# Modulated block: Fourier and mLSTM token mixing, then product-key expert lookup

A Trainium2 kernel in raw Bass, and a series of changes to it. Each change is traced through the code, then its result is given.

The kernel runs one block over 256 tokens on five instruction queues, ordered against each other only by named semaphores. The sync queue streams the first eight chunks of `w_mod` and the chunks of `w_in`, `w_out` and `w_query` through the two buffers `W[0]` and `W[1]`, and the tensor queue's `w_free` count allows each reload. Normalised, modulated tokens are projected, mixed by a Fourier branch and an mLSTM branch, and added back into `B`. The last phase takes 16 groups, eight for each block of 128 tokens, with 16 picks per token in a group: the vector queue picks expert indices, the pool queue gathers rows of `expert_u` into ring slots 4 to 7 and rows of `expert_v` into slots 0 to 3, and `dot` forms the expert scores. The scalar queue turns each weight into a diagonal matrix, the tensor queue accumulates the weighted rows in PSUM, and `u_free` and `pair_free`, which are both first raised by 4, return the slots.

## The inputs

The reference program's inputs, by name, type and shape:

~~~text
x: float32 [1, 256, 2048]
c: float32 [1, 2048]
ctx: float32 [1, 256, 2048]
c_ctx: float32 [2048]
w_mod: float32 [1, 2048, 12288]
b_mod: float32 [1, 12288]
g_norm_mix: float32 [1, 2048]
g_norm_ffn: float32 [1, 2048]
w_in: float32 [1, 2048, 4128]
b_gate: float32 [1, 32]
conv_qk: float32 [1, 3, 3, 1024]
g_fourier: float32 [1, 1024]
g_mlstm: float32 [1, 1024]
w_out: float32 [1, 2048, 2048]
w_query: float32 [1, 2048, 2048]
sub_keys: float32 [1, 8, 2, 128, 128]
expert_u: float32 [1, 16384, 2048]
expert_v: float32 [1, 16384, 2048]
g_final: float32 [2048]
~~~

## The kernel

This version passes the check below. Parts that the changes do not touch are left out, as marked.

~~~python
from contextlib import ExitStack
import numpy as np
import concourse.bass as bass
from concourse import mybir
from concourse.alu_op_type import AluOpType as ALU
F32 = mybir.dt.float32
U32 = mybir.dt.uint32
ACT = mybir.ActivationFunctionType
AX_X = mybir.AxisListType.X
P = 128
D = 2048
KB = D // P
T = 256
TB = T // P
GRID_W = 64
ROWS = T // GRID_W
CH = 512
KH = KB // 2
FW = D // 2
FG = 4
GW = FW // FG
MH = 8
DV = 128
DK = 64
EPS = 1e-6
PH = 8
NK = 128
TOPK = 16
FAR = -1e30
LOWEST = -3e38
FN_BANKS = ((0, 1), (5, 6))
REDUCE_BEHIND = [3, 5, 7, 11, 15, 17, 19, 21, 24, 26]
J0 = 4
PICK_STEPS = 24
C_ID = 0
C_DFT = C_ID + P
C_MASK = C_DFT + 2 * CH
C_IOTA = C_MASK + 2 * P
C_ONE = C_IOTA + 16
C_EPS = C_ONE + 32
C_ZERO = C_EPS + 1
C_ALL = C_ZERO + P + 15
V_C = 0
V_B = 32
V_G = 64
V_CONV = 80
V_ALL = V_CONV + 72
W_IN_CHUNKS = [3, 2, 4, 5, 0, 1, 6, 7]
GATE_ROWS = [0, 64, 32, 96]
NG = 104
MODB = 16
MODB_EARLY, MODB_LATE = 2, 12
def constants():
    c = np.zeros((P, C_ALL), np.float32)
    c[:, C_ID:C_ID + P] = np.eye(P)
    for b in range(2):
        a = 2 * np.pi * ((np.outer(b * P + np.arange(P), np.arange(T))) % T) / T
        c[:, C_DFT + b * CH:C_DFT + b * CH + T] = np.cos(a)
        c[:, C_DFT + b * CH + T:C_DFT + (b + 1) * CH] = np.sin(a)
    s, j = np.meshgrid(np.arange(P), np.arange(P), indexing="ij")
    c[:, C_MASK:C_MASK + P] = np.where(s <= j, 0.0, FAR)
    c[:, C_MASK + P:C_MASK + 2 * P] = np.where(s >= j, 0.0, FAR)
    c[:, C_IOTA:C_IOTA + 16] = np.arange(16)
    c[:, C_ONE:C_ONE + 32] = 1.0
    c[:, C_EPS] = EPS
    return c
def build(nc, x, c, ctx, c_ctx, w_mod, b_mod, g_norm_mix, g_norm_ffn, w_in, b_gate, conv_qk,
          g_fourier, g_mlstm, w_out, w_query, sub_keys, expert_u, expert_v, g_final, consts, out):
    with ExitStack() as stack:
        def sb(name, shape, dt=F32):
            return stack.enter_context(nc.sbuf_tensor(name, shape, dt))
        def sem(name):
            return stack.enter_context(nc.semaphore(name))
        ps = stack.enter_context(nc.psum_tensor("ps", [P, 8, CH], F32))
        ring = sb("ring", [P, 8, D])
        A = sb("A", [P, TB, D])
        B = sb("B", [P, TB, D])
        H = sb("H", [P, KB, CH])
        KT = sb("KT", [P, 4, 2 * T])
        QT = sb("QT", [P, 4, T])
        VX = sb("VX", [P, 4, MH, DV + 1])
        modrow = sb("modrow", [P, D])
        gy = sb("gy", [P, D])
        K = sb("K", [P, C_ALL])
        wg = sb("wg", [P, KB, NG])
        acc = sb("acc", [P, 2, CH])
        qh = sb("qh", [P, 2, 4, T])
        vec = sb("vec", [P, V_ALL])
        shT = sb("shT", [P, 2, KB])
        gT = sb("gT", [P, 2, KB])
        gsb = sb("gsb", [NG, 2 * T])
        t1 = sb("t1", [40, 2 * T])
        t2 = sb("t2", [40, 2 * T])
        negm = sb("negm", [40, T])
        bg = sb("bg", [NG, 1])
        uT = sb("uT", [P, 6, 40])
# ... lines 97 to 106 left out
        W = [ringf[:, i * KH * CH:(i + 1) * KH * CH].rearrange("p (k n) -> p k n", k=KH)
# ... lines 108 to 114 left out
        hm = B[:, 1, :].rearrange("p (b n) -> p b n", b=2)
        pts = Hf[:, 6144:8192].rearrange("p (r b n) -> p r b n", r=2, b=2)
        tmp = ringf[:, 0:4 * D]
        yT = Hf[:, 0:4096].rearrange("p (k t) -> p k t", k=KB)
        ga1, sh2 = Hf[:, 4096:6144], Hf[:, 6144:8192]
        ga2 = KTf[:, 0:D]
        g2 = VXf[:, 0:D]
        h2T = yT
        keys_raw = gy[:].rearrange("p (h n) -> p h n", h=2 * PH)
        keysT = modrow[:].rearrange("p (h n) -> p h n", h=2 * PH)
        sc = Hf[:, 4096:8192]
        xtmp = QTf[:, 0:2 * CH]
        stage = QTf[:, 0:2 * NK]
        cand, work = QTf[:, 256:512], QTf[:, 512:768]
        siu, pos, half = (QTf[:, a:z].bitcast(U32) for a, z in ((768, 800), (800, 816), (816, 832)))
        halff, sv, si = QTf[:, 832:848], QTf[:, 848:880], QTf[:, 880:912]
        top, sel, eflt = QTf[:, 912:928], QTf[:, 928:960], QTf[:, 960:976]
        topd, dots, wgt, act_t, soft = (VXf[:, D + 256 * i:D + 256 * (i + 1)] for i in range(5))
        sums = VXf[:, D + 1280:D + 1296]
        eidx = flat(acc)[:, 0:256].bitcast(U32)
        wgf = flat(wg)
        diag = wgf[:, 0:4 * P].rearrange("p (s n) -> p s n", s=4)
        slot_idx = wgf[:, 4 * P:4 * P + 8].bitcast(U32)
        names = """picked pick_step sums_inv ld_const ld_c ld_rows ld_x ld_ctx ld_wg ld_bg ld_gy ld_bm
        ld_x2 ld_gffn ld_keys ld_gfin wg_zero modrow_zero silu_c vec_psum vec_ready moda_free
        modcol_psum mod_ready ssq std rstd xn_ready xT_psum ht_act ht_dve w_free m_free modb_red
        modb_free proj_free gates_psum abs_ready ln_ready thr_in thr_ready u_ready uT_psum
        uT_ready kconv qconv k_ready q_ready ones_v fn1_done fn1_free fn2_done fn2_free s_done
        diag_in exp_done p_done num_done num_free y_ready yT_psum yT_ready bc_psum bc_free
        g2_ready o_sig hsq out_free x1_ready ssq2 std2 h2_ready h2T_psum h2T_ready keys_psum
        keys_ready q_free score_psum score_ready u_free pair_free dots_ready gelu_done wgt_ready
        diag_ready copied ssq3 std3 final_ready stored dve act""".split()
        S = {n: sem(n) for n in names}
        w_ld = [sem(f"w_ld{i}") for i in range(2)]
        m_ld = [sem(f"m_ld{i}") for i in range(2)]
        u_ld = [sem(f"u_ld{i}") for i in range(4)]
        v_ld = [sem(f"v_ld{i}") for i in range(4)]
        def chain(engine, name):
            count = [0]
            def link(ins):
                count[0] += 1
                ins.then_inc(S[name], 1)
                engine.wait_ge(S[name], count[0])
            return link
        def dve_chain(engine):
            def steps(n):
                count = [0]
                def step(ins):
                    count[0] += 1
                    assert count[0] <= PICK_STEPS
                    ins.then_inc(S["pick_step"], 1)
                    engine.wait_ge(S["pick_step"], n * PICK_STEPS + count[0])
                return step
            return steps
        block = stack.enter_context(nc.Block())
        @block.sync
        def _(sp):
            sp.dma_start(K[:], consts).then_inc(S["ld_const"], 16)
            def load(piece, src, kh, n0):
                sp.dma_start(W[piece % 2], src[kh * KH * P:(kh + 1) * KH * P, n0].rearrange(
                    "(k p) n -> p k n", p=P)).then_inc(w_ld[piece % 2], 16)
            wm, wi = w_mod[0], w_in[0]
            for kh in range(2):
                load(kh, wm, kh, bass.ds(0, CH))
            sp.dma_start(A[:], x[0].rearrange("(b p) d -> p b d", p=P)).then_inc(S["ld_x"], 16)
            sp.dma_start(B[:], ctx[0].rearrange("(b p) d -> p b d", p=P)).then_inc(S["ld_ctx"], 16)
            with sp.Fori(1, 8) as n:
                for kh in range(2):
                    sp.wait_ge(S["w_free"], n * 2 + (kh - 1))
                    load(kh, wm, kh, bass.ds(n * CH, CH))
            for i, n in enumerate(W_IN_CHUNKS):
                for kh in range(2):
                    sp.wait_ge(S["w_free"], 16 + 2 * i + kh - 1)
                    load(kh, wi, kh, bass.ds(n * CH, CH))
            sp.wait_ge(S["y_ready"], 1)
            for base, src in ((32, w_out[0]), (40, w_query[0])):
                with sp.Fori(0, 4) as n:
                    for kh in range(2):
                        sp.wait_ge(S["w_free"], n * 2 + (base + kh - 1))
                        load(kh, src, kh, bass.ds(n * CH, CH))
            for b in range(TB):
                sp.wait_ge(S["final_ready"], b + 1)
                sp.dma_start(out[0, b * P:(b + 1) * P, :], B[:, b, :]).then_inc(S["stored"], 16)
            sp.wait_ge(S["stored"], 16 * TB)
        @block.gpsimd
        def _(pool):
            nc.gpsimd.memset(wg[:], 0.0).then_inc(S["wg_zero"], 1)
            nc.gpsimd.memset(bg[:], 0.0).then_inc(S["wg_zero"], 1)
            nc.gpsimd.memset(modrow[:], 0.0).then_inc(S["modrow_zero"], 1)
            pool.wait_ge(S["wg_zero"], 2)
            gates0 = 8 * CH
            for g, r in enumerate(GATE_ROWS):
                pool.dma_start(wg[:, :, r:r + MH],
                               w_in[0][:, gates0 + g * MH:gates0 + (g + 1) * MH].rearrange(
                                   "(k p) n -> p k n", p=P)).then_inc(S["ld_wg"], 16)
                pool.dma_start(bg[r:r + MH, :], b_gate[0:1, g * MH:(g + 1) * MH].rearrange(
                    "a n -> n a")).then_inc(S["ld_bg"], 16)
            pool.wait_ge(S["modrow_zero"], 1)
            for r in range(4):
                pool.dma_start(modrow[32 * r:32 * r + 1, :], b_mod[0:1, (2 + r) * D:(3 + r) * D]
                               ).then_inc(S["ld_bm"], 16)
            pool.dma_start(gy[:, 0:FW], g_fourier.to_broadcast([P, FW])).then_inc(S["ld_gy"], 16)
            pool.dma_start(gy[:, FW:D], g_mlstm.to_broadcast([P, FW])).then_inc(S["ld_gy"], 16)
            pool.wait_ge(S["w_free"], 11)
            wm = w_mod[0]
            def load(m, kh):
                pool.dma_start(W[2 + kh], wm[kh * KH * P:(kh + 1) * KH * P,
                                             bass.ds(m * CH + 2 * D, CH)].rearrange(
                    "(k p) n -> p k n", p=P)).then_inc(m_ld[kh], 16)
            for kh in range(2):
                load(0, kh)
            def load_from(m0, m1):
                with pool.Fori(m0, m1) as m:
                    for kh in range(2):
                        pool.wait_ge(S["m_free"], m * 2 + (kh - 1))
                        load(m, kh)
            load_from(1, MODB_LATE + 1)
            pool.wait_ge(S["num_done"], 4 * MH)
            pool.dma_start(g2, g_norm_ffn.to_broadcast([P, D])).then_inc(S["ld_gffn"], 16)
            pool.wait_ge(S["y_ready"], 1)
            pool.dma_start(B[:], x[0].rearrange("(b p) d -> p b d", p=P)).then_inc(S["ld_x2"], 16)
            pool.dma_start(keys_raw, sub_keys[0].rearrange("h p n d -> n (h p) d")
                           ).then_inc(S["ld_keys"], 16)
            load_from(MODB_LATE + 1, MODB)
            pool.wait_ge(S["keys_psum"], 16)
            pool.dma_start(gy[:], g_final.rearrange("(a d) -> a d", a=1).to_broadcast([P, D])
                           ).then_inc(S["ld_gfin"], 16)
            def gather(table, slot, rank, index, count, loaded):
                nc.gpsimd.tensor_copy(index, eidx[:, bass.ds(rank, 1)]).then_inc(S["copied"], 1)
                pool.wait_ge(S["copied"], count)
                pool.nop(nofuse=True)
                nc.gpsimd.indirect_dma_start(
                    ring[:, slot, :], None, table, bass.IndirectOffsetOnAxis(ap=index, axis=0)
                ).then_inc(loaded, 16)
            def gather_u(rank, s, count):
                pool.wait_ge(S["u_free"], rank + 1)
                gather(expert_u[0], 4 + s, rank, slot_idx[:, s:s + 1], count, u_ld[s])
            def gather_v(rank, s, count):
                pool.wait_ge(S["pair_free"], rank + 1)
                gather(expert_v[0], s, rank, slot_idx[:, 4 + s:5 + s], count, v_ld[s])
            quads = TOPK // 4
            pool.wait_ge(S["picked"], 1)
            with pool.Fori(0, quads) as q:
                for s in range(4):
                    gather_u(q * 4 + s, s, q * 4 + (s + 1))
            pool.wait_ge(S["w_free"], 48)
            with pool.Fori(1, TB * PH) as g:
                pool.wait_ge(S["picked"], g + 1)
                pool.nop(nofuse=True)
                with pool.Fori(0, quads) as q:
                    for s in range(4):
                        done = g * 32 + q * 8 + (2 * s - 16)
                        gather_u(g * TOPK + q * 4 + s, s, done + 1)
                        gather_v(g * TOPK + q * 4 + (s - TOPK), s, done + 2)
            with pool.Fori(0, quads) as q:
                for s in range(4):
                    last = (TB * PH - 1) * TOPK
                    gather_v(q * 4 + (last + s), s, q * 4 + (2 * last + TOPK + s + 1))
        @block.scalar
        def _(act):
            link = chain(act, "act")
            nc_a = nc.scalar
            def fnet_out(g):
                act.wait_ge(S["fn2_done"], g + 1)
                for b in range(TB):
                    src = ps[:, (2, 7)[g % 2], b * T:(b + 1) * T]
                    nc_a.copy(A[:, b, g * GW:(g + 1) * GW], src)
                    nc_a.activation(tmp[:, (g * 2 + b) * GW:(g * 2 + b + 1) * GW], src, ACT.Square,
                                    accum_out=st[:, 8 + b * FG + g:9 + b * FG + g]
                                    ).then_inc(S["fn2_free"], 1)
            act.dma_start(rows[0:KB, 0:P], c[0].rearrange("(k p) -> k p", p=P)).then_inc(S["ld_c"], 16)
            act.dma_start(rows[KB:2 * KB, 0:P], c_ctx.rearrange("(k p) -> k p", p=P)
                          ).then_inc(S["ld_c"], 16)
            act.dma_start(rows[0:32, P:2 * P], b_mod[0, 0:2 * D].rearrange("(k p) -> k p", p=P)
                          ).then_inc(S["ld_rows"], 16)
            act.dma_start(rows[0:KB, 2 * P:3 * P], g_norm_mix[0].rearrange("(k p) -> k p", p=P)
                          ).then_inc(S["ld_rows"], 16)
            act.dma_start(conv_rows, conv_qk[0].rearrange("a b n -> (a b) n")
                          ).then_inc(S["ld_rows"], 16)
            act.wait_ge(S["ld_c"], 32)
            nc_a.activation(rows[:, 0:P], rows[:, 0:P], ACT.Silu).then_inc(S["silu_c"], 1)
            act.wait_ge(S["ld_const"], 16)
            for i, (tile, loaded) in enumerate(((B, "ld_ctx"), (A, "ld_x"))):
                act.wait_ge(S[loaded], 16)
                for b in range(TB):
                    o = (2 * i + b) * D
                    nc_a.activation(Hf[:, o:o + D], tile[:, b, :], ACT.Square,
                                    accum_out=st[:, 2 * i + b:2 * i + b + 1]).then_inc(S["ssq"], 1)
            act.wait_ge(S["ssq"], 4)
            nc_a.activation(st[:, 4:8], st[:, 0:4], ACT.Sqrt, bias=eps, scale=1.0 / D
                            ).then_inc(S["std"], 1)
            act.wait_ge(S["mod_ready"], 1)
            for k in range(0, KB, 2):
                act.wait_ge(S["xT_psum"], k + 1)
                for side, c_ in ((0, 1), (1, 0)):
                    cols = slice(side * T, (side + 1) * T)
                    ins = nc_a.activation(H[:, k, cols], ps[:, k % 6, cols], ACT.Identity,
                                          bias=shT[:, c_, k:k + 1], scale=gT[:, c_, k:k + 1])
                ins.then_inc(S["ht_act"], 1)
            act.wait_ge(S["ld_bg"], 64)
            act.wait_ge(S["gates_psum"], 1)
            nc_a.activation(gsb[:], ps[0:NG, 0, :], ACT.Identity, bias=bg[:]
                            ).then_inc(S["proj_free"], 1)
            group = 1
            for i, n in enumerate(W_IN_CHUNKS[:4]):
                act.wait_ge(S["w_free"], 16 + 2 * (i + 1))
                for j in range(4):
                    bank = ps[:, group % 7, :]
                    if n == 3:
                        dst, src = kraw[:, j, :], bank
                    elif n == 2:
                        dst, src = qraw[:, j, :], bank[:, 0:T]
                    else:
                        h0 = (n - 4) * 4
                        dst = VX[:, j, h0:h0 + 4, 0:DV]
                        src = bank.rearrange("p (h d) -> p h d", h=4)
                    nc_a.copy(dst, src).then_inc(S["proj_free"], 1)
                    group += 1
                if n == 2:
                    act.wait_ge(S["abs_ready"], 1)
# ... lines 335 to 351 left out
            for h in range(MH):
                if h % 2 == 1:
                    i = 4 + h // 2
                    n = W_IN_CHUNKS[i]
                    act.wait_ge(S["w_free"], 16 + 2 * (i + 1))
                    col = n * CH if n < 2 else FW + (n - 6) * CH
                    for b in range(TB):
# ... lines 359 to 415 left out
            for n in range(4):
                act.wait_ge(S["w_free"], 40 + 2 * (n + 1))
                for i in range(2):
                    nc_a.copy(qh[:, n % 2, 2 * i:2 * i + 2, :],
                              ps[:, 2 * (n % 2) + i, :].rearrange("p (j t) -> p j t", j=2)
                              ).then_inc(S["q_free"], 1)
                for b in range(TB):
                    act.wait_ge(S["score_psum"], TB * n + b + 1)
                    o = b * 2 * PH * NK + n * CH
                    nc_a.copy(sc[:, o:o + CH], ps[:, 4 + 2 * (n % 2) + b, :]
                              ).then_inc(S["score_ready"], 1)
            with act.Fori(0, TB * PH) as g:
                act.wait_ge(S["dots_ready"], g + 1)
                nc_a.activation(soft[:, bass.ds(g * TOPK, TOPK)], topd[:, bass.ds(g * TOPK, TOPK)],
                                ACT.Exp, accum_out=sums[:, bass.ds(g, 1)])
                nc_a.activation(act_t[:, bass.ds(g * TOPK, TOPK)], dots[:, bass.ds(g * TOPK, TOPK)],
                                ACT.Gelu_apprx_tanh).then_inc(S["gelu_done"], 1)
                act.wait_ge(S["wgt_ready"], g + 1)
                for r in range(TOPK):
                    act.wait_ge(S["pair_free"], g * TOPK + (r + 1))
                    nc_a.activation(diag[:, r % 4, :], ident, ACT.Copy,
                                    scale=wgt[:, bass.ds(g * TOPK + r, 1)]
                                    ).then_inc(S["diag_ready"], 1)
            for b in range(TB):
# ... lines 440 to 444 left out
        def _(pe):
            mm, tr = nc.tensor.matmul, nc.tensor.transpose
            pe.wait_ge(S["ld_const"], 16)
            pe.wait_ge(S["silu_c"], 1)
            pe.wait_ge(S["ld_rows"], 48)
            tr(ps[:, 7, V_C:V_C + 32], rows[:, 0:P], ident[0:32, 0:32])
            tr(ps[:, 7, V_B:V_B + 32], rows[:, P:2 * P], ident[0:32, 0:32])
# ... lines 452 to 456 left out
            pe.wait_ge(S["vec_ready"], 1)
            with pe.Fori(0, 4) as n2:
                for par in range(2):
                    pe.wait_ge(S["moda_free"], n2 * 2 + (par + 1))
                    for kh in range(2):
                        pe.wait_ge(w_ld[kh], n2 * 32 + (16 * par + 16))
                        for k in range(KH):
                            kk = kh * KH + k
                            ins = mm(ps[0:2, par, :], vec[:, kk:32:KB], W[kh][:, k, :],
                                     start=kk == 0, stop=kk == KB - 1)
                        ins.then_inc(S["w_free"], 1)
            pe.wait_ge(S["moda_free"], 2 + 8)
            for j in range(2 * KB):
# ... lines 470 to 485 left out
            def reduce_modb(m):
                pe.wait_ge(S["m_free"], 2 * (m + 1))
                if m >= 1:
                    pe.wait_ge(S["modb_free"], m)
                r = 32 * (m // 4)
                mm(ps[r:r + 32, 7, :], ones32, acc[:, m % 2, :], start=True, stop=True
                   ).then_inc(S["modb_red"], 1)
            def project(i, kh, banks):
                n = W_IN_CHUNKS[i]
                pe.wait_ge(w_ld[kh], 16 * (8 + i + 1))
                for j, number in enumerate(banks):
# ... lines 497 to 510 left out
                    if j == len(banks) - 1:
                        ins.then_inc(S["w_free"], 1)
                    if (step := 8 * i + 4 * kh + j) in REDUCE_BEHIND and i < 4:
                        reduce_modb(MODB_EARLY + REDUCE_BEHIND.index(step))
# ... lines 515 to 570 left out
            def positions(g):
                if g >= 2:
                    pe.wait_ge(S["fn1_free"], 2 * (g - 1))
                for b in range(2):
                    for t in range(TB):
                        ins = mm(ps[:, FN_BANKS[g % 2][b], :],
                                 A[:, t, g * GW + b * P:g * GW + (b + 1) * P], dft[:, t, :],
                                 start=t == 0, stop=t == TB - 1)
                ins.then_inc(S["fn1_done"], 1)
            def channels(g):
                pe.wait_ge(S["fn1_free"], 2 * (g + 1))
                if g >= 2:
                    pe.wait_ge(S["fn2_free"], 2 * (g - 1))
                for t in range(TB):
                    for i in range(4):
                        part, b = i // 2, i % 2
                        ins = mm(ps[:, (2, 7)[g % 2], t * T:(t + 1) * T],
                                 pts[:, g % 2, b, part * T + t * P:part * T + (t + 1) * P],
                                 dft[:, b, part * T:(part + 1) * T], start=i == 0, stop=i == 3)
                ins.then_inc(S["fn2_done"], 1)
# ... lines 591 to 607 left out
            def spread(r, n):
                mm(ps[:, 4 + n, :], K[:, C_ID + r:C_ID + r + 1].to_broadcast([P, P]),
                   modrow[:, n * CH:(n + 1) * CH], start=True, stop=True
                   ).then_inc(S["bc_psum"], 1)
# ... lines 612 to 617 left out
            pe.wait_ge(S["yT_ready"], KB)
            with pe.Fori(0, 2) as n2:
                for par in range(2):
                    for b in range(TB):
                        pe.wait_ge(S["out_free"], n2 * 4 + (2 * par + b + 1))
                    for kh in range(2):
                        pe.wait_ge(w_ld[kh], n2 * 32 + 16 * (16 + par + 1))
                        for b in range(TB):
                            for k in range(KH):
                                kk = kh * KH + k
                                ins = mm(ps[:, 2 * par + b, :], yT[:, kk, b * P:(b + 1) * P],
                                         W[kh][:, k, :], start=kk == 0, stop=kk == KB - 1)
                        ins.then_inc(S["w_free"], 1)
                    pe.wait_ge(S["m_free"], n2 * 4 + 2 * (MODB_LATE + par + 1))
                    pe.wait_ge(S["modb_free"], n2 * 2 + (MODB_LATE + par))
# ... lines 633 to 637 left out
            for n in range(4):
                spread(96, n)
            for i in range(2 * PH):
                tr(ps[:, i // 4, (i % 4) * P:(i % 4 + 1) * P], keys_raw[:, i, :], ident
                   ).then_inc(S["keys_psum"], 1)
# ... lines 643 to 653 left out
            for n in range(4):
                if n >= 2:
                    pe.wait_ge(S["q_free"], 2 * (n - 1))
                for kh in range(2):
                    pe.wait_ge(w_ld[kh], 16 * (20 + n + 1))
                    for j in range(4):
                        for k in range(KH):
                            kk = kh * KH + k
                            ins = mm(ps[:, 2 * (n % 2) + j // 2, (j % 2) * T:(j % 2 + 1) * T],
                                     W[kh][:, k, j * P:(j + 1) * P], h2T[:, kk, :],
                                     start=kk == 0 and j % 2 == 0, stop=kk == KB - 1,
                                     skip_group_check=True)
                    ins.then_inc(S["w_free"], 1)
                pe.wait_ge(S["q_free"], 2 * (n + 1))
                for b in range(TB):
                    if n >= 2:
                        pe.wait_ge(S["score_ready"], TB * (n - 2) + b + 1)
                    for i in range(4):
                        ins = mm(ps[:, 4 + 2 * (n % 2) + b, i * P:(i + 1) * P],
                                 qh[:, n % 2, i, b * P:(b + 1) * P], keysT[:, 4 * n + i, :],
                                 start=True, stop=True)
                    ins.then_inc(S["score_psum"], 1)
            pe.wait_ge(S["score_ready"], 8)
            for b in range(TB):
                for n in range(4):
                    ins = mm(ps[:, 4 * b + n, :], zeros, K[:, 0:CH], start=True, stop=True)
                if b == 0:
                    ins.then_inc(S["pair_free"], 4)
                quads = PH * TOPK // 4
                with pe.Fori(b * quads, (b + 1) * quads) as q:
                    for s in range(4):
                        pe.wait_ge(S["diag_ready"], q * 4 + (s + 1))
# ... lines 686 to 692 left out
        def _(dve):
# ... lines 694 to 722 left out
            for n in range(8):
                dve.wait_ge(S["w_free"], 2 * n + 2)
                v.tensor_copy(moda[:, n * CH:(n + 1) * CH], ps[0:2, n % 2, :]
                              ).then_inc(S["moda_free"], 1)
# ... lines 727 to 747 left out
            def modb_out(m):
                dve.wait_ge(S["modb_red"], m + 1)
                r = 32 * (m // 4)
                row = modrow[r:r + 1, (m % 4) * CH:(m % 4 + 1) * CH]
                v.tensor_tensor(row, ps[r:r + 1, 7, :], row, ALU.add).then_inc(S["modb_free"], 1)
            def conv_k(j):
                taps = vec[:, V_CONV + 9 * (4 + j):V_CONV + 9 * (5 + j)]
                link(v.tensor_scalar(KT[:, j, 0:T], kraw[:, j, 0:T], taps[:, 4:5], None, ALU.mult))
                link(v.scalar_tensor_tensor(out=KT[:, j, 1:T], in0=kraw[:, j, 0:T - 1],
                                            scalar=taps[:, 3:4], in1=KT[:, j, 1:T],
                                            op0=ALU.mult, op1=ALU.add))
                link(v.scalar_tensor_tensor(out=KT[:, j, 0:T - 1], in0=kraw[:, j, 1:T],
                                            scalar=taps[:, 5:6], in1=KT[:, j, 0:T - 1],
                                            op0=ALU.mult, op1=ALU.add))
                conv_grid(KT[:, j, T:2 * T], kraw[:, j, T:2 * T], taps, "kconv")
            def conv_grid(dst, src, taps, done):
                link(v.tensor_scalar(dst, src, taps[:, 4:5], None, ALU.mult))
                d = dst.rearrange("p (r w) -> p r w", r=ROWS)
                s = src.rearrange("p (r w) -> p r w", r=ROWS)
                around = [i for i in range(9) if i != 4]
                for i in around:
# ... lines 769 to 775 left out
                    if i == around[-1]:
                        ins.then_inc(S[done], 1)
                    else:
                        link(ins)
            def gates():
                fg = t1
                dve.wait_ge(S["proj_free"], 1)
                link(v.tensor_copy(fg[:], gsb[64:104, :]))
                link(v.scalar_tensor_tensor(out=t2[:], in0=fg[:], scalar=-1.0, in1=fg[:],
                                            op0=ALU.mult, op1=ALU.max))
                v.tensor_scalar(t1[:], fg[:], 0.0, None, ALU.min).then_inc(S["abs_ready"], 1)
# ... lines 787 to 832 left out
            def diagonals(h):
                dve.wait_ge(S["s_done"], h + 1)
                for d in range(2):
                    for b in range(2):
                        w = wexp[:, d, 2 + b, b * P:(b + 1) * P]
                        ins = v.scalar_tensor_tensor(
                            out=w, in0=ps[:, 2, d * T + b * P:d * T + (b + 1) * P],
                            scalar=uT[:, 2 + b, 32 * d + h:32 * d + h + 1],
                            in1=K[:, C_MASK + d * P:C_MASK + (d + 1) * P], op0=ALU.add, op1=ALU.add)
                    ins.then_inc(S["diag_in"], 1)
# ... lines 843 to 856 left out
            def flat2(ap):
                return ap.rearrange("p s j -> p (s j)")
# ... lines 859 to 917 left out
            for n in range(4):
                modb(MODB_LATE + n)
                if n >= 1:
                    modb_out(MODB_LATE + n - 1)
                dve.wait_ge(S["w_free"], 32 + 2 * n + 2)
                for b in range(TB):
                    o = B[:, b, n * CH:(n + 1) * CH]
                    t = xtmp[:, b * CH:(b + 1) * CH]
                    v.tensor_tensor(t, ps[:, 2 * (n % 2) + b, :], ga1[:, n * CH:(n + 1) * CH],
                                    ALU.mult).then_inc(S["out_free"], 1)
                    dve.wait_ge(S["out_free"], 4 + 2 * n + b + 1)
                    v.tensor_tensor(o, o, t, ALU.add).then_inc(S["x1_ready"], 1)
            modb_out(MODB - 1)
            dve.wait_ge(S["std2"], 1)
            link(v.reciprocal(st[:, 4:6], st[:, 2:4]))
            for b in range(TB):
                link(v.scalar_tensor_tensor(out=A[:, b, :], in0=B[:, b, :], scalar=st[:, 4 + b:5 + b],
                                            in1=g2, op0=ALU.mult, op1=ALU.mult))
                v.tensor_tensor(A[:, b, :], A[:, b, :], sh2, ALU.add).then_inc(S["h2_ready"], 1)
            v.memset(small[:, 3:4], 0.0).then_inc(S["u_free"], 4)
            iota = K[:, C_IOTA:C_IOTA + TOPK]
            steps = dve_chain(dve)
            def pick(g, n):
                step = steps(n)
                def top16(values, indices, src, scratch):
                    dve.nop(nofuse=True)
                    step(v.max(values[:, 0:8], src))
                    dve.nop(nofuse=True)
                    v.max_index(indices[:, 0:8], values[:, 0:8], src)
                    step(v.match_replace(scratch, values[:, 0:8], src, LOWEST))
                    dve.nop(nofuse=True)
                    step(v.max(values[:, 8:16], scratch))
                    dve.nop(nofuse=True)
                    return v.max_index(indices[:, 8:16], values[:, 8:16], scratch)
                grid = [P, TOPK, TOPK]
                sq = lambda t: t.rearrange("p (a c) -> p a c", a=TOPK)
                step(v.tensor_copy(stage, sc[:, bass.ds(g * (2 * NK), 2 * NK)]))
                for p_ in range(2):
                    ins = top16(sv[:, 16 * p_:16 * p_ + 16], siu[:, 16 * p_:16 * p_ + 16],
                                stage[:, p_ * NK:(p_ + 1) * NK], work[:, p_ * NK:(p_ + 1) * NK])
                step(ins)
                v.tensor_copy(si, siu)
                step(v.tensor_tensor(sq(cand), sv[:, 0:16].unsqueeze(2).to_broadcast(grid),
                                     sv[:, 16:32].unsqueeze(1).to_broadcast(grid), ALU.add))
                step(top16(top, pos, cand, work))
                for p_ in range(2):
                    op, k = (ALU.logical_shift_right, 4) if p_ == 0 else (ALU.bitwise_and, 15)
                    step(v.tensor_scalar(half, pos, k, None, op))
                    step(v.tensor_copy(halff, half))
                    step(v.tensor_tensor(sq(work), halff.unsqueeze(2).to_broadcast(grid),
                                         iota.unsqueeze(1).to_broadcast(grid), ALU.is_equal))
                    step(v.tensor_tensor(sq(work), sq(work), si[:, 16 * p_:16 * p_ + 16].unsqueeze(1)
                                         .to_broadcast(grid), ALU.mult))
                    step(v.reduce_sum(sel[:, p_ * 16:(p_ + 1) * 16], sq(work), AX_X))
                step(v.scalar_tensor_tensor(out=eflt, in0=sel[:, 0:16], scalar=float(NK),
                                            in1=sel[:, 16:32], op0=ALU.mult, op1=ALU.add))
                v.tensor_tensor(topd[:, bass.ds(g * TOPK, TOPK)], top,
                                top[:, 0:1].to_broadcast([P, TOPK]), ALU.subtract)
                v.tensor_copy(eidx[:, bass.ds(g * TOPK, TOPK)], eflt).then_inc(S["picked"], 1)
                dve.wait_ge(S["picked"], n + 1)
            def dot(g, b):
                for r in range(TOPK):
                    s = r % 4
                    dve.wait_ge(u_ld[s], g * 64 + 16 * (r // 4 + 1))
                    v.scalar_tensor_tensor(
                        out=ring[:, 4 + s, :], in0=ring[:, 4 + s, :], scalar=1.0, in1=A[:, b, :],
                        op0=ALU.mult, op1=ALU.mult,
                        accum_out=dots[:, bass.ds(g * TOPK + r, 1)]).then_inc(S["u_free"], 1)
                dve.wait_ge(S["u_free"], g * TOPK + (TOPK + 4))
                v.memset(small[:, 2:3], 0.0).then_inc(S["dots_ready"], 1)
                dve.wait_ge(S["gelu_done"], g + 1)
                v.reciprocal(small[:, 1:2], sums[:, bass.ds(g, 1)]).then_inc(S["sums_inv"], 1)
                dve.wait_ge(S["sums_inv"], g + 1)
                v.scalar_tensor_tensor(
                    out=wgt[:, bass.ds(g * TOPK, TOPK)], in0=act_t[:, bass.ds(g * TOPK, TOPK)],
                    scalar=small[:, 1:2], in1=soft[:, bass.ds(g * TOPK, TOPK)],
                    op0=ALU.mult, op1=ALU.mult).then_inc(S["wgt_ready"], 1)
            dve.wait_ge(S["score_ready"], 1)
            pick(0, 0)
            pick(1, 1)
            for b, g0, g1 in ((0, 0, PH), (1, PH, 2 * PH - 2)):
                with dve.Fori(g0, g1) as g:
                    dot(g, b)
                    dve.wait_ge(S["score_ready"], 8)
                    pick(g + 2, g + 2)
            with dve.Fori(2 * PH - 2, 2 * PH) as g:
                dot(g, 1)
            dve.wait_ge(S["ld_gfin"], 16)
            for b in range(TB):
                dve.wait_ge(S["pair_free"], 4 + P * (b + 1))
                for n in range(4):
                    t = ring[:, 4 + b, n * CH:(n + 1) * CH]
                    ins = v.tensor_tensor(t, ps[:, 4 * b + n, :], ga2[:, n * CH:(n + 1) * CH], ALU.mult)
                link(ins)
                v.tensor_tensor(B[:, b, :], B[:, b, :], ring[:, 4 + b, :], ALU.add
                                ).then_inc(S["ssq3"], 1)
                dve.wait_ge(S["std3"], b + 1)
                link(v.reciprocal(st[:, 4 + b:5 + b], st[:, 2 + b:3 + b]))
                v.scalar_tensor_tensor(out=B[:, b, :], in0=B[:, b, :], scalar=st[:, 4 + b:5 + b],
                                       in1=gy[:], op0=ALU.mult, op1=ALU.mult
                                       ).then_inc(S["final_ready"], 1)
INPUTS = ["x", "c", "ctx", "c_ctx", "w_mod", "b_mod", "g_norm_mix", "g_norm_ffn", "w_in", "b_gate",
          "conv_qk", "g_fourier", "g_mlstm", "w_out", "w_query", "sub_keys", "expert_u", "expert_v",
          "g_final"]
def kernel(**inputs):
    from concourse import bacc
    from concourse.bass_utils import run_bass_kernel_spmd
    nc = bacc.Bacc("TRN2", target_bir_lowering=False, num_devices=1)
    arrays = {f"in_{n}": np.ascontiguousarray(inputs[n]) for n in INPUTS}
    arrays["in_consts"] = constants()
    args = [nc.dram_tensor(n, a.shape, mybir.dt.from_np(a.dtype), kind="ExternalInput").ap()
            for n, a in arrays.items()]
    out = nc.dram_tensor("out_x", (1, T, D), F32, kind="ExternalOutput").ap()
    build(nc, *args, out)
    result = run_bass_kernel_spmd(nc, [arrays], core_ids=[0])
    return result.results[0]["out_x"]
~~~

## The check

Each version is built for the chip and then run in the instruction-level simulator with its race detector on. The run must end, and the outputs must be finite and agree with the reference within bounds. A version can fail by a data race (a PSUM bank conflict among them), a semaphore race, a deadlock, NaN or inf, wrong values, a read of memory that it has not written, or a refusal by the build. The simulator fills memory that was never written with NaN and refuses most reads of bytes that still belong to an earlier tile.

## Change 1, to the kernel above

This one passes the check and is taken as given; a later change starts from it.

~~~diff
--- before.py
+++ after.py
@@ -174,14 +174,19 @@
                 sp.dma_start(W[piece % 2], src[kh * KH * P:(kh + 1) * KH * P, n0].rearrange(
                     "(k p) n -> p k n", p=P)).then_inc(w_ld[piece % 2], 16)
             wm, wi = w_mod[0], w_in[0]
+            sp.wait_ge(S["ld_c"], 32)
+            sp.wait_ge(S["ld_rows"], 48)
             for kh in range(2):
                 load(kh, wm, kh, bass.ds(0, CH))
+            def load_moda(n0, n1):
+                with sp.Fori(n0, n1) as n:
+                    for kh in range(2):
+                        sp.wait_ge(S["w_free"], n * 2 + (kh - 1))
+                        load(kh, wm, kh, bass.ds(n * CH, CH))
+            load_moda(1, 3)
             sp.dma_start(A[:], x[0].rearrange("(b p) d -> p b d", p=P)).then_inc(S["ld_x"], 16)
             sp.dma_start(B[:], ctx[0].rearrange("(b p) d -> p b d", p=P)).then_inc(S["ld_ctx"], 16)
-            with sp.Fori(1, 8) as n:
-                for kh in range(2):
-                    sp.wait_ge(S["w_free"], n * 2 + (kh - 1))
-                    load(kh, wm, kh, bass.ds(n * CH, CH))
+            load_moda(3, 8)
             for i, n in enumerate(W_IN_CHUNKS):
                 for kh in range(2):
                     sp.wait_ge(S["w_free"], 16 + 2 * i + kh - 1)
~~~

## Change 2, on top of change 1

~~~diff
--- before.py
+++ after.py
@@ -31,6 +31,7 @@
 FN_BANKS = ((0, 1), (5, 6))
 REDUCE_BEHIND = [3, 5, 7, 11, 15, 17, 19, 21, 24, 26]
 J0 = 4
+LAG = 2
 PICK_STEPS = 24
 C_ID = 0
 C_DFT = C_ID + P
@@ -207,6 +208,7 @@
             nc.gpsimd.memset(bg[:], 0.0).then_inc(S["wg_zero"], 1)
             nc.gpsimd.memset(modrow[:], 0.0).then_inc(S["modrow_zero"], 1)
             pool.wait_ge(S["wg_zero"], 2)
+            pool.wait_ge(S["w_free"], 2)
             gates0 = 8 * CH
             for g, r in enumerate(GATE_ROWS):
                 pool.dma_start(wg[:, :, r:r + MH],
@@ -258,23 +260,24 @@
                 pool.wait_ge(S["pair_free"], rank + 1)
                 gather(expert_v[0], s, rank, slot_idx[:, 4 + s:5 + s], count, v_ld[s])
             quads = TOPK // 4
-            pool.wait_ge(S["picked"], 1)
-            with pool.Fori(0, quads) as q:
-                for s in range(4):
-                    gather_u(q * 4 + s, s, q * 4 + (s + 1))
+            for g in range(LAG):
+                pool.wait_ge(S["picked"], g + 1)
+                with pool.Fori(0, quads) as q:
+                    for s in range(4):
+                        gather_u(q * 4 + (g * TOPK + s), s, q * 4 + (g * TOPK + s + 1))
             pool.wait_ge(S["w_free"], 48)
-            with pool.Fori(1, TB * PH) as g:
+            with pool.Fori(LAG, TB * PH) as g:
                 pool.wait_ge(S["picked"], g + 1)
                 pool.nop(nofuse=True)
                 with pool.Fori(0, quads) as q:
                     for s in range(4):
-                        done = g * 32 + q * 8 + (2 * s - 16)
+                        done = g * (2 * TOPK) + q * 8 + (2 * s - LAG * TOPK)
                         gather_u(g * TOPK + q * 4 + s, s, done + 1)
-                        gather_v(g * TOPK + q * 4 + (s - TOPK), s, done + 2)
-            with pool.Fori(0, quads) as q:
+                        gather_v(g * TOPK + q * 4 + (s - LAG * TOPK), s, done + 2)
+            left = (TB * PH - LAG) * TOPK
+            with pool.Fori(0, LAG * quads) as q:
                 for s in range(4):
-                    last = (TB * PH - 1) * TOPK
-                    gather_v(q * 4 + (last + s), s, q * 4 + (2 * last + TOPK + s + 1))
+                    gather_v(q * 4 + (left + s), s, q * 4 + (TB * PH * TOPK + left + s + 1))
         @block.scalar
         def _(act):
             link = chain(act, "act")
@@ -990,9 +993,10 @@
                         accum_out=dots[:, bass.ds(g * TOPK + r, 1)]).then_inc(S["u_free"], 1)
                 dve.wait_ge(S["u_free"], g * TOPK + (TOPK + 4))
                 v.memset(small[:, 2:3], 0.0).then_inc(S["dots_ready"], 1)
-                dve.wait_ge(S["gelu_done"], g + 1)
+            def weights(g, nth):
+                dve.wait_ge(S["gelu_done"], nth)
                 v.reciprocal(small[:, 1:2], sums[:, bass.ds(g, 1)]).then_inc(S["sums_inv"], 1)
-                dve.wait_ge(S["sums_inv"], g + 1)
+                dve.wait_ge(S["sums_inv"], nth)
                 v.scalar_tensor_tensor(
                     out=wgt[:, bass.ds(g * TOPK, TOPK)], in0=act_t[:, bass.ds(g * TOPK, TOPK)],
                     scalar=small[:, 1:2], in1=soft[:, bass.ds(g * TOPK, TOPK)],
@@ -1000,13 +1004,18 @@
             dve.wait_ge(S["score_ready"], 1)
             pick(0, 0)
             pick(1, 1)
-            for b, g0, g1 in ((0, 0, PH), (1, PH, 2 * PH - 2)):
+            dot(0, 0)
+            dve.wait_ge(S["score_ready"], 8)
+            pick(2, 2)
+            for b, g0, g1 in ((0, 1, PH), (1, PH, 2 * PH - 2)):
                 with dve.Fori(g0, g1) as g:
                     dot(g, b)
-                    dve.wait_ge(S["score_ready"], 8)
+                    weights(g - 1, g)
                     pick(g + 2, g + 2)
             with dve.Fori(2 * PH - 2, 2 * PH) as g:
                 dot(g, 1)
+                weights(g - 1, g)
+            weights(2 * PH - 1, 2 * PH)
             dve.wait_ge(S["ld_gfin"], 16)
             for b in range(TB):
                 dve.wait_ge(S["pair_free"], 4 + P * (b + 1))
~~~

The change gathers `expert_u` rows two groups ahead of `expert_v` rows, splits `weights` from `dot` to run one group later, and holds the pool queue's first loads until `w_free` is 2. Two things are to be checked: whether the waits on `u_free`, `pair_free`, `gelu_done` and `wgt_ready` form no cycle, and whether each `copied` count equals the index copies issued up to its gather.

`u_free` and `pair_free` are both first raised by 4. In pool group g, `gather_u` of rank 16g+i thus waits for dot step 16g+i-4, and `gather_v` of rank 16(g-2)+i for pair 16(g-2)+i-4. That pair needs `wgt_ready` of at most g-1, which `weights(g - 1, g)` adds in vector pass g-1, before `dot(g)` begins. In pass g the same call awaits `gelu_done` g; the scalar queue gets there after the diagonals of group g-2, whose last needs pair 16(g-2)+11, and that row stands ahead of the last row of `dot(g)` on the pool queue. The closing `gather_v` loop waits on `pair_free` and its own index copies alone. The rows of group 1 now stand ahead of the wait for `w_free` 48 and need steps of `dot(1)`, which comes after `score_ready` 8; the tensor, scalar and sync queues reach that count without a gather. The new wait for `w_free` 2 is met in the tensor queue's first pass, whose printed waits name no semaphore that the pool queue adds to. There is no cycle.

Every gather issues one index copy. Groups 0 and 1 count 1 to 32. At g = 2, `done` starts at 64 - 32 = 32 and grows by 2 per s, 8 per q and 32 per g, reaching 480 after 14 groups. The closing loop counts 256 + 224 + 1 = 481 up to 512. Each count equals the copies issued.

Verdict: it passes the check.

Result: the version passed the check.

## Change 3, on top of change 2

~~~diff
--- before.py
+++ after.py
@@ -175,19 +175,14 @@
                 sp.dma_start(W[piece % 2], src[kh * KH * P:(kh + 1) * KH * P, n0].rearrange(
                     "(k p) n -> p k n", p=P)).then_inc(w_ld[piece % 2], 16)
             wm, wi = w_mod[0], w_in[0]
-            sp.wait_ge(S["ld_c"], 32)
-            sp.wait_ge(S["ld_rows"], 48)
             for kh in range(2):
                 load(kh, wm, kh, bass.ds(0, CH))
-            def load_moda(n0, n1):
-                with sp.Fori(n0, n1) as n:
-                    for kh in range(2):
-                        sp.wait_ge(S["w_free"], n * 2 + (kh - 1))
-                        load(kh, wm, kh, bass.ds(n * CH, CH))
-            load_moda(1, 3)
             sp.dma_start(A[:], x[0].rearrange("(b p) d -> p b d", p=P)).then_inc(S["ld_x"], 16)
             sp.dma_start(B[:], ctx[0].rearrange("(b p) d -> p b d", p=P)).then_inc(S["ld_ctx"], 16)
-            load_moda(3, 8)
+            with sp.Fori(1, 8) as n:
+                for kh in range(2):
+                    sp.wait_ge(S["w_free"], n * 2 + (kh - 1))
+                    load(kh, wm, kh, bass.ds(n * CH, CH))
             for i, n in enumerate(W_IN_CHUNKS):
                 for kh in range(2):
                     sp.wait_ge(S["w_free"], 16 + 2 * i + kh - 1)
~~~

The change drops the sync queue's waits on `ld_c` and `ld_rows` and puts the `A` and `B` loads back before one loop over `w_mod` chunks 1 to 7. Two things are to be checked: whether `w_free` reaches the 2 that the pool queue awaits without any load behind that wait, and whether the unguarded first loads into `W[0]` and `W[1]` overlap no bytes in use.

The second `w_free` increment is the `kh` = 1 matmul of the tensor queue's first pass. Ahead of it stand `ld_const` and `w_ld` from the sync queue, `silu_c` and `ld_rows` from the scalar queue, `vec_ready` and `moda_free`; the pool queue adds to none of them. The pool's wait is unchanged from the version it starts from. The diff only deletes two sync waits and issues `A` and `B`, which have no wait, earlier. It adds no dependency, so 2 is reached with every pool load still held.

`W[0]` and `W[1]` are `ringf` columns 0 to 8191, ring slots 0 to 3, since `KH * CH` is 4096. The tensor queue reads them only after `w_ld` reaches 16, and their first reloads await `w_free` 1 and 2. `tmp` and `gather_v` use these slots much later; pool chunks go to columns from 8192. The deleted waits ordered `W` only after the row loads landed, while the tensor queue's transposes read `rows` after that same landing. Those reads already stood unordered beside the `W` writes, so the bytes are separate. The sync queue's code, with its unguarded `A` and `B` loads, is again that of the kernel above, which passes the check.

Verdict: it passes the check.

Result: the version passed the check.

## Change 4, on top of change 2

~~~diff
--- before.py
+++ after.py
@@ -1014,8 +1014,6 @@
                     pick(g + 2, g + 2)
             with dve.Fori(2 * PH - 2, 2 * PH) as g:
                 dot(g, 1)
-                weights(g - 1, g)
-            weights(2 * PH - 1, 2 * PH)
             dve.wait_ge(S["ld_gfin"], 16)
             for b in range(TB):
                 dve.wait_ge(S["pair_free"], 4 + P * (b + 1))
~~~

The change removes the `weights(g - 1, g)` call from the vector queue's last group loop and the `weights(2 * PH - 1, 2 * PH)` call after it. Two things are to be checked: whether `wgt_ready` reaches the `g + 1` that the scalar queue awaits for every group through the last, and whether `pair_free` reaches the counts that `gather_v` and the final loop await.

The calls that remain are in the loops over g = 1 to 7 and g = 8 to 13, where `weights(g - 1, g)` serves groups 0 to 12. Each adds one, so `wgt_ready` ends at 13. In its pass g = 13 the scalar queue awaits 14 at `act.wait_ge(S["wgt_ready"], g + 1)`. It stops before that group's diagonals, leaving `diag_ready` at 13 × 16 = 208.

The tensor queue needs 209 for rank 208, so `pair_free` stays at 4 + 208 = 212. In pool group 15, `gather_u` of rank 240+i alternates with `gather_v` of rank 208+i. The first four `gather_v` ask for 209 to 212 and pass; rank 212 asks for 213 and holds, after row 244 and before row 245.

In `dot(15)`, step r = 5 needs row 245 in slot 5: 61 loads give 976, while 960 + 32 = 992 is awaited. Vector waits for pool, pool for tensor, tensor for scalar, and scalar for a call that no longer exists. The final loop and its waits for 132 and 260 are never reached, so `final_ready` stays 0 and the sync queue cannot store.

Verdict: it deadlocks.

Result: the version deadlocked.

~~~text
DeadlockException: Deadlock detected!
simulate(): machine quiescent with 5 timeline(s) still parked — deadlock:
  The program has branches, so an instruction said to be still to come may never run.
  Core 0: ACT is stuck at I-1038 (RegisterAlu, just before kernel.py:444): wgt_ready (Sem183) is 13 and must be >= 14. Everything found on this core that adds to it has run; DVE I-4741 (TensorScalarPtr, kernel.py:1000) is the last in program order.
  Core 0: PE is stuck at I-5160 (FusedRegOps, just before kernel.py:696): diag_ready (Sem184) is 208 and must be >= 209. ACT I-1046 (Activation, kernel.py:444) adds 1 on each pass of its loop, and ACT is stuck in that loop at I-1038; 15 more instructions would add to it.
[cut]
~~~
